# A change to a kernel

A Trainium2 kernel in raw Bass. Each change is traced through the code before it is run; then its result is given, and at the end why.

## The inputs

From the reference program:

~~~python
D_MODEL = 1024
BATCH = 1
SEQ = 256
DEPTH = 1
N_RET_HEADS = 8
RET_HEAD_DIM = D_MODEL // N_RET_HEADS
RET_WIDTH = N_RET_HEADS * RET_HEAD_DIM
RET_CHUNK = 128
ROPE_BASE = 10000.0
CONV_WIDTH = D_MODEL
CONV_GROUPS = 8
CONV_K = 3
FFN_HIDDEN = -(-8 * D_MODEL // (3 * 256)) * 256
EPS = 1e-6
N_MOD = 6
IN_SPLITS = [RET_WIDTH, RET_WIDTH, RET_WIDTH, RET_WIDTH,
             CONV_WIDTH, CONV_WIDTH, CONV_WIDTH,
             D_MODEL, D_MODEL]
IN_COLS = sum(IN_SPLITS)
DEPTH_2 = 2
CHUNK = 64
N_MIXERS = 2
N_RWKV = (DEPTH_2 + 1) // 2
N_MLSTM = DEPTH_2 // 2
NEG = -1e30
RW_HEAD = 64
RW_HEADS = D_MODEL // RW_HEAD
LORA_W = 64
LORA_A = 64
LORA_G = 160
RW_SEGS = (D_MODEL, LORA_W, D_MODEL, D_MODEL, LORA_A, LORA_G)
RW_IN = sum(RW_SEGS)
GN_EPS = 64e-5
ML_HEADS = 8
ML_QK = D_MODEL // 2 // ML_HEADS
ML_V = D_MODEL // ML_HEADS
ML_QKW = 2 * ML_HEADS * ML_QK
ML_VW = ML_HEADS * ML_V
ML_IN = ML_QKW + 2 * ML_VW + 2 * ML_HEADS
CONV_W = 4
GATE_CAP = 15.0
def setup_inputs(seed=0):
    out = dict(first_inputs(seed))
    for name, value in second_inputs(seed + 1).items():
        if name != "x":
            out[name + "_2"] = value
    return out
def setup_inputs(seed=0):
    import zlib
    import numpy as np
    out = dict(_drawn_inputs(seed))
    spreads = {}
    factors = {'ada_b': 3.178,
     'norm_mix_g': 8.0,
     'norm_ffn_g': 64.0,
     'final_norm_g': 2.8,
     'rw_w2_2': 8.0,
     'rw_a0_2': 8.0,
     'rw_k_k_2': 46.748,
     'rw_k_a_2': 23.237,
     'rw_gn_w_2': 31.853,
     'rw_gn_b_2': 64.0,
     'ml_conv_b_2': 8.0,
     'ml_b_i_2': 64.0,
     'ml_hn_w_2': 35.489,
     'ret_w_out': 4.312}
    for name, (base, spread) in spreads.items():
        noise = np.random.default_rng([zlib.crc32(name.encode()), seed]).standard_normal(out[name].shape)
        drawn = base * np.exp(spread * noise) if base else spread * noise
        out[name] = __import__('jax').numpy.asarray(drawn.astype(out[name].dtype))
    for name, factor in factors.items():
        out[name] = (out[name] * factor).astype(out[name].dtype)
    return out
~~~

## The kernel

This version passes the check below. Parts that the changes do not touch are left out, as marked.

~~~python
from contextlib import ExitStack
import concourse.bass as bass
import numpy as np
from concourse import mybir
F32 = mybir.dt.float32
F32R = mybir.dt.float32r
I32 = mybir.dt.int32
ALU = mybir.AluOpType
ACT = mybir.ActivationFunctionType
P = 128
D = 1024
T = 256
NF = D // P
PLANE = NF * T
FFN = 2816
NH = FFN // P
EPS = 1e-6
GN_EPS = 64e-5
KAPPA = float(np.exp(-0.5))
CH = 64
LEVELS = 5
CAP = 15.0
RING = 4
KT = 4
COLS = 512
SLOT = KT * COLS
NPLANES = 15
C_ID, C_ONE, C_BLK, C_MASK, C_LVL = 0, 128, 256, 384, 640
C_CAUS = C_LVL + 128 * (LEVELS + 1)
C_FREQ = C_CAUS + P
C_ZERO = C_FREQ + 2
NCONST = C_ZERO + 64
TWO_PI = (6.28125, 0.0019350051879882812, 3.019916050561733e-07)
VECS = [("c", 8), ("c_2", 8), ("ada_b", 48), ("ada_b_2", 96), ("norm_mix_g", 8), ("norm_ffn_g", 8),
# ... lines 35 to 37 left out
VOFF = {}
# ... lines 39 to 42 left out
NVEC = _n
# ... lines 44 to 69 left out
def build(nc, d):
    ctx = ExitStack()
    with ctx:
        def sb(name, shape, dt=F32):
            return ctx.enter_context(nc.sbuf_tensor(name, shape, dt))
        sems = {}
        def S(name):
            if name not in sems:
                sems[name] = ctx.enter_context(nc.semaphore(name))
            return sems[name]
# ... lines 80 to 82 left out
        X = sb("X", [P, NF, T])
        cst = sb("cst", [P, NCONST])
# ... lines 85 to 95 left out
        for first, n in ((0, 1), (1, 1), (2, 1), (3, 1), (4, 1), (5, 1), (2, 3), (5, 3)):
            with ExitStack() as at_plane:
                if first:
                    at_plane.enter_context(nc.sbuf_tensor(f"below{first}_{n}", [P, first, PLANE], F32))
                parts_r[first, n] = at_plane.enter_context(nc.sbuf_tensor(f"parts{first}_{n}", [P, n, PLANE], F32R))
        arena = sb("arena", [P, NPLANES, PLANE])
        acc = [ctx.enter_context(nc.psum_tensor(f"acc{b}", [P, 1024], F32)) for b in range(2)]
        aux = [ctx.enter_context(nc.psum_tensor(f"aux{b}", [P, 512], F32)) for b in range(4)]
        def pl(i):
            return arena[:, i, :].rearrange("p (f t) -> p f t", t=T)
        def plr(i):
            return parts_r[i, 1][:, 0, :].rearrange("p (f t) -> p f t", t=T)
        def bcast(ap, n):
            return ap.rearrange("p (a t) -> p a t", a=1).to_broadcast([ap.shape[0], n, ap.shape[1]])
        def cc(o, n=P):
            return cst[:, o:o + n]
        def V(name, i=0, n=1, rows=P):
            return vec[0:rows, VOFF[name] + i:VOFF[name] + i + n]
        ident, ones, blk = cc(C_ID), cc(C_ONE), cc(C_BLK)
        block = ctx.enter_context(nc.Block())
        acc_jobs, aux_jobs = {}, {}
        def wait_filled(e, kind, name):
            a, n = (acc_jobs, 2) if kind == "acc" else (aux_jobs, 4)
            a = a[name]
            e.wait_ge(S(f"{kind}_filled{a % n}"), a // n + 1)
            return (acc if kind == "acc" else aux)[a % n]
        def drained(kind, name):
            a, n = (acc_jobs, 2) if kind == "acc" else (aux_jobs, 4)
            return S(f"{kind}_drained{a[name] % n}")
        def wait_drained(e, kind, name):
            a, n = (acc_jobs, 2) if kind == "acc" else (aux_jobs, 4)
            a = a[name]
            e.wait_ge(S(f"{kind}_drained{a % n}"), a // n + 1)
# ... lines 129 to 134 left out
        def add_slot(kind, dst, srcs):
            slots.append((kind, dst, srcs))
            return len(slots) - 1
        def landed(e, j):
            n = sum(len(slots[i][2]) for i in range(j % RING, j + 1, RING))
            e.wait_ge(S(f"w_landed{j % RING}"), 16 * n)
        def rows_of(w, k0, n, c0, ncols):
            return (P, 0, n, ncols, w[k0 * P:(k0 + n) * P, c0:c0 + ncols].rearrange("(k p) n -> p k n", p=P))
        def ada_half():
            g, half = len(ada_slots) // 2, len(ada_slots) % 2
            if g < 36:
                w = (d["ada_w"][0], d["ada_w_2"][0], d["ada_w_2"][1])[g // 12]
                ada_slots.append(add_slot("ada", None, [rows_of(w, KT * half, KT, (g % 12) * COLS, COLS)]))
        def ahead(name, n):
            j, n_split = job_last[name], 0
            while j + 1 < min(len(slots), job_last[name] + RING) and n_split < n:
                j += 1
                n_split += slots[j][0] == "split"
            return j
        NO_ADA = ("ga", "gb", "co", "ro", "mo", "wl", "al", "w2", "a2", "gl", "g2", "gt")
        ADA_TWICE = ("fu00", "fu01", "fu10", "fu11")
        N_FIRST = 4
        def ada_sum(g):
            return arena[:, 10, COLS * g:COLS * (g + 1)] if g < N_FIRST else adaacc[:, :]
        A_IN, B_IN = (0, 1), (2, 3)
        HID_HI, HID_LO = 2, 5
        AR = arena[:, 4:6, :].rearrange("p a n -> p (a n)").rearrange("p (f g r t) -> p f g r t", f=NF, g=2, r=2)
        MM = arena[:, 11:15, :].rearrange("p a n -> p (a n)").rearrange("p (h q) -> p h q", q=512)
        TI = arena[:, 2, :].rearrange("p (h t) -> p h t", t=P)
        TT = arena[:, 3, :].rearrange("p (h t) -> p h t", t=P)
        NM = arena[:, 1, 0:1024].rearrange("p (b n) -> p b n", n=512)
        UU = arena[:, 1, 1024:2048].rearrange("p (b n) -> p b n", n=512)
        BTOK, KTOK = arena[:, 9, 0:1024], arena[:, 9, 1024:2048]
        XSA = arena[:, 2, 0:1024]
        SAT = arena[:, 2, 1024:2048]
# ... lines 170 to 176 left out
        gts = arena[0:NF, 8, 0:2048].rearrange("p (b t) -> p b t", t=T)
        dbuf = arena[:, 9, 0:1920].rearrange("p (b t) -> p b t", t=384)
        ebuf = arena[:, 10, 0:1024].rearrange("p (b t) -> p b t", t=T)
        silug = arena[:, 8, :].rearrange("p (b m t) -> p b m t", b=2, t=T)
        prod = arena[:, 9, :].rearrange("p (b m t) -> p b m t", b=2, t=T)
        def hid(base):
            return parts_r[base, 3][:, :, :].rearrange("p a n -> p (a n)")[:, 0:NH * T].rearrange(
                "p (f t) -> p f t", t=T)
        def tok(plane):
            return arena[:, plane, :].rearrange("p (g n) -> p g n", g=2)
        FW = [512] * 5 + [256]
        def level_steps(lv):
            steps = [("u", 0), ("u", 1), ("v", 0), ("u", 2), ("v", 1), ("t", 0), ("u", 3), ("v", 2), ("t", 1),
                     ("v", 3), ("t", 2), ("t", 3)]
            return [st for st in steps if lv < LEVELS or st[0] != "t"]
        @block.tensor
        def _(pe):
            FILLER = 7
            n_used, n_hi_used, n_in, n_h = [0], [0], [0], [0]
            def begin(kind, name):
                jobs, n = (acc_jobs, 2) if kind == "acc" else (aux_jobs, 4)
                a = jobs[name] = len(jobs)
                if a >= n:
                    pe.wait_ge(S(f"{kind}_drained{a % n}"), a // n)
                return (acc if kind == "acc" else aux)[a % n], S(f"{kind}_filled{a % n}"), a // n + 1
            def mm(out, lhsT, rhs, start, stop):
                return pe.matmul(out, lhsT, rhs, start=start, stop=stop, skip_group_check=True)
            def ada_reduce(g):
                ps, filled, _ = begin("aux", f"ada{g}")
                pe.wait_ge(S("ada_summed"), g + 1)
                for m in range(4):
                    last = mm(ps[:, m:m + 1], ada_sum(g)[:, m * P:(m + 1) * P], ones[:, 0:1], m == 0, True)
                last.then_inc(filled, 1)
            def new_input(n=NF):
                base = n_in[0]
                n_in[0] += n
                return lambda k: pe.wait_ge(S("in_ready"), base + k + 1)
            def parts_input():
                base = n_h[0]
                n_h[0] += NF
                return (lambda k: pe.wait_ge(S("h_hi"), base + k + 1)), new_input()
            streamed = []
            def stream(name, w, c0, ncols, nk, x_hi, x_lo, ready=None, tiles=None, srcs=None, reuse=None,
                       before_end=None, filler=0):
                tiles = tiles or [(m * P, P, m) for m in range(ncols // P)]
                todo = []
                if reuse is not None:
                    todo = [(0, nk, reuse)]
                else:
                    for k0 in range(0, nk, KT if ncols > 256 else 8):
                        n = min(KT if ncols > 256 else 8, nk - k0)
                        src = srcs if srcs else [rows_of(w, k0, n, c0, ncols)]
                        todo.append((k0, n, add_slot("split" if x_lo is not None else "raw", None, src)))
                        if name in ADA_TWICE and k0 == 0:
                            ada_half()
                ps, filled, nth = begin("acc", name)
                for i in range(filler):
                    mm(ps[:, 0:T], ones, cst[:, 0:T], True, True)
                after_job[name] = []
                def reduce_ready(before):
                    while 2 * len(streamed) + 1 < len(ada_slots) and ada_slots[2 * len(streamed) + 1] < before:
                        g = len(streamed)
                        streamed.append(g)
                        ada_reduce(g)
                        after_job[name].append(g)
                for k0, n, j in todo:
                    if x_lo is not None:
                        q = len(split_of)
                        split_of.append(j)
                        pe.wait_ge(S("w_hi"), q + 1)
                        w_h, w_l = whi[:, q % 2, :], wlo[:, q % 2, :]
                        if isinstance(ready, tuple):
                            parts = [(w_h, (x_hi,), ready[0]), (w_l, (x_hi,), None), (w_h, (x_lo,), ready[1])]
                        else:
                            parts = [(w_h, (x_hi, x_lo), ready), (w_l, (x_hi,), None)]
                    else:
                        landed(pe, j)
                        parts = [(ring[:, j % RING, :], (x_hi,), ready)]
                    for i, (wt, xs, wait) in enumerate(parts):
                        if i == 1:
                            if len(parts) == 2:
                                n_hi_used[0] += 1
                                last.then_inc(S("w_hi_used"), 1)
                                hi_used.append((S("w_hi_used"), n_hi_used[0]))
                            reduce_ready(j)
                            if before_end and k0 + n == nk:
                                before_end()
                            pe.wait_ge(S("w_split"), q + 1)
                        for i_m, (off, wd, m) in enumerate(tiles):
                            for k in range(n):
                                if wait and i_m == 0:
                                    wait(k0 + k)
                                rows = P if not srcs or k < len(srcs) - 1 else srcs[-1][0]
                                for x in xs:
                                    o = k * ncols + off
                                    last = mm(ps[0:wd, m * T:(m + 1) * T], wt[0:rows, o:o + wd],
                                              x[0:rows, k0 + k, :],
                                              k0 + k == 0 and i == 0 and x is xs[0] and m % 2 == 0,
                                              k0 + k == nk - 1 and i == len(parts) - 1)
                    if k0 + n < nk:
                        n_used[0] += 1
                        last.then_inc(S("w_used"), 1)
                        end = (S("w_used"), n_used[0])
                    else:
                        last.then_inc(filled, 1)
                        end = (filled, nth)
                    if x_lo is not None and len(parts) == 3:
                        hi_used.append(end)
                    if x_lo is not None:
                        used.append(end)
                    else:
                        freed[j] = end
                job_last[name] = max(j for _, _, j in todo)
                reduce_ready(job_last[name])
                if name[0:2] not in NO_ADA:
                    ada_half()
                return todo[-1][2]
            def norm(i, fs=range(NF)):
                if fs[0] == 0:
                    norm_ps[0] = begin("aux", f"norm{i}")[0:2]
                ps, filled = norm_ps[0]
                for f in fs:
                    pe.wait_ge(S("sq_ready"), NF * i + f + 1)
                    last = mm(ps[:, 0:T], ones, pl(14)[:, f, :], f == 0, f == NF - 1)
                if fs[-1] == NF - 1:
                    last.then_inc(filled, 1)
            norm_ps = [None]
            first_half, second_half = range(NF // 2), range(NF // 2, NF)
            def sums(name, sem, lhsT, plane, j):
                ps, filled, _ = begin("aux", f"{name}{j}")
                pe.wait_ge(S(sem), j + 1)
                mm(ps[:, :], lhsT, arena[:, plane, 512 * j:512 * (j + 1)], True, True).then_inc(filled, 1)
            def to_tokens(name, plane, g, b, waits):
                ps, filled, _ = begin("aux", f"{name}{g}{b}")
                waits()
                for m in range(4):
                    last = pe.matmul(ps[:, m * P:(m + 1) * P], pl(plane)[:, 4 * b + m, g * P:(g + 1) * P], ident,
                                     is_transpose=True, start=m == 0, stop=True, skip_group_check=True)
                last.then_inc(filled, 1)
            def ffn(l, wg, cg, wu, cu, wd, next_norm):
                x = (plr(0), plr(1))
                r = parts_input()
                for c, n in enumerate(FW):
                    stream(f"fg{l}{c}", wg, cg + COLS * c, n, NF, *x, ready=r if c == 0 else None,
                           filler=FILLER if c == 0 else 0)
                    stream(f"fu{l}{c}", wu, cu + COLS * c, n, NF, *x)
                r = new_input(NH)
                for c in range(2):
                    stream(f"fd{l}{c}", wd, COLS * c, COLS, NH, hid(HID_HI), hid(HID_LO), ready=r if c == 0 else None,
                           before_end=(lambda: norm(next_norm, first_half)) if c == 1 else None)
                norm(next_norm, second_half)
            def pair(name, w, c0, planes, ready=None, next_norm=None, filler=0):
                for c in range(2):
                    stream(f"{name}{c}", w, c0 + COLS * c, COLS, NF, plr(planes[0]), plr(planes[1]),
                           ready=ready if c == 0 else None, filler=filler if c == 0 else 0,
                           before_end=(lambda: norm(next_norm, first_half)) if next_norm and c == 1 else None)
                if next_norm:
                    norm(next_norm, second_half)
            for half in range(2 * N_FIRST):
                ada_half()
            pe.wait_ge(S("cst_in"), 16)
            for g in range(N_FIRST):
                if g == N_FIRST - 2:
                    norm(0)
                streamed.append(g)
                ada_reduce(g)
            w_in = d["w_in"][0]
            pair("q", w_in, 0, A_IN, parts_input())
            pe.wait_ge(S("cst_in"), 32)
            pair("k", w_in, D, A_IN)
            pair("v", w_in, 2 * D, A_IN)
            pair("g", w_in, 3 * D, A_IN)
            for g in range(2):
                for b in range(2):
                    to_tokens("vt", 4, g, b, lambda: wait_drained(pe, "acc", f"v{b}"))
            pair("b", w_in, 4 * D, A_IN)
            def ret_scores(h):
                ps, filled, _ = begin("aux", f"rs{h}")
                pe.wait_ge(S("roped"), 2)
                mm(ps[:, 0:T], pl(3)[:, h, 0:P], pl(2)[:, h, :], True, True)
                mm(ps[:, T:T + P], pl(3)[:, h, P:T], pl(2)[:, h, P:T], False, True).then_inc(filled, 1)
            def weighted(name, h, w, vplane, sem, n, den):
                ps, filled, _ = begin("aux", f"{name}{h}")
                pe.wait_ge(S(sem), n)
                last = mm(ps[:, 0:T], tok(vplane)[:, 0, h * P:(h + 1) * P], w[:, 0:T], True, False)
                last = mm(ps[:, P:T], tok(vplane)[:, 1, h * P:(h + 1) * P], w[:, T:T + P], False, True)
                if den:
                    last = mm(ps[:, T:2 * T], ones, w[:, 0:T], False, False)
                    last = mm(ps[:, T + P:2 * T], ones, w[:, T:T + P], False, True)
                last.then_inc(filled, 1)
            def ret_y(h):
                if h == 0:
                    for g in range(2):
                        for b in range(2):
                            wait_drained(pe, "aux", f"vt{g}{b}")
                weighted("ry", h, pbuf[:, h % 2, :], 5, "ret_w", h + 1, False)
            ret_scores(0)
            ret_scores(1)
            for n, (c0, nm) in enumerate([(5, "c"), (6, "u")]):
                for c in range(2):
                    stream(f"{nm}{c}", w_in, c0 * D + COLS * c, COLS, NF, plr(0), plr(1))
                    h = 2 * (2 * n + c)
                    ret_y(h)
                    ret_y(h + 1)
                    if h + 2 < NF:
                        ret_scores(h + 2)
                        ret_scores(h + 3)
            stream("ga0", w_in, 7 * D, COLS, NF, plr(0), plr(1))
            for h in range(NF):
                wait_drained(pe, "aux", f"ry{h}")
            for j in range(4):
                sums("rmean", "ry_all", ones, 13, j)
            stream("ga1", w_in, 7 * D + COLS, COLS, NF, plr(0), plr(1))
            for j in range(4):
                sums("rvar", "ret_sq", ones, 14, j)
            pair("gb", w_in, 8 * D, A_IN)
            pair("co", d["conv_w_out"][0], 0, B_IN, parts_input())
            pair("ro", d["ret_w_out"][0], 0, A_IN, parts_input())
            pair("mo", d["mix_w_out"][0], 0, B_IN, new_input(), 1)
            ffn(0, d["ffn_w_gate"][0], 0, d["ffn_w_up"][0], 0, d["ffn_w_down"][0], 2)
            norm(3)
            w_in = d["rw_w_in_2"][0]
            def small(name, w, c0, ncols, x, ready, tiles):
                stream(name, w, c0, ncols, NF, x, None, ready=ready, tiles=tiles)
            small("wl", w_in, D, 64, pl(0), new_input(), [(0, 64, 0)])
            small("al", w_in, 3 * D + 64, 64, pl(1), new_input(), [(0, 64, 0)])
            four = lambda c: [(c * COLS + m * P, P, m) for m in range(4)]
            for nm, src, w, x in (("w2", "wl", d["rw_w2_2"][0], lora[:, 0:1, :]),
                                  ("a2", "al", d["rw_a2_2"][0], lora[:, 1:2, :]),
                                  ("g2", "gl", d["rw_g2_2"][0], lora[:, 2:4, :])):
                if nm == "g2":
                    pair("r", w_in, 0, (0, 1), new_input())
                    pair("kk", w_in, D + 64, (4, 5), new_input())
                    small("gl", w_in, 3 * D + 128, 160, pl(14), new_input(), [(0, P, 0), (P, 32, 1)])
                    for j in range(4):
                        sums("kkn", "kk_sq", blk, 3, j)
                wait_drained(pe, "acc", src)
                if nm == "g2":
                    srcs = [(P, 0, 1, D, w[0:P, :].rearrange("(k p) n -> p k n", k=1)),
                            (32, D, 1, D, w[P:P + 32, :].rearrange("(k p) n -> p k n", k=1))]
                    nk = 2
                else:
                    srcs = [(64, 0, 1, D, w.rearrange("(k p) n -> p k n", k=1))]
                    nk = 1
                j = stream(nm + "0", w, 0, D, nk, x, None, tiles=four(0), srcs=srcs)
                stream(nm + "1", w, 0, D, nk, x, None, tiles=four(1), srcs=srcs, reuse=j)
            for j in range(4):
                sums("bon", "rk_ready", blk, 11, j)
            pair("vv", w_in, 2 * D + 64, (0, 1), new_input())
            for g in range(2):
                for b in range(2):
                    to_tokens("wt", 11, g, b, lambda: wait_drained(pe, "acc", f"vv{b}"))
            rows = [slice(0, 64), slice(64, 128)]
            bh, kh = pl(7), pl(10)
            for g in range(2):
                gs = slice(g * P, (g + 1) * P)
                for h in range(16):
                    f, i = h // 2, h % 2
                    ps, filled, _ = begin("aux", f"m{g}{h}")
                    if h == 0 and g == 0:
                        pe.wait_ge(S("hats"), 8)
                    mm(ps[:, 0:T], bh[rows[i], f, gs], AR[rows[i], f, g, :, :], True, True)
                    mm(ps[:, T:2 * T], kh[rows[i], f, gs], AR[rows[i], f, g, :, :], False, True).then_inc(filled, 1)
                for b in range(4):
                    ps, filled, _ = begin("aux", f"t{g}{b}")
                    pe.wait_ge(S("tt_ready"), (LEVELS + 1) * 4 * g + b + 1)
                    for m in range(4):
                        last = pe.matmul(ps[:, m * P:(m + 1) * P], TT[:, 4 * b + m, :], ident, is_transpose=True,
                                         start=m == 0, stop=True, skip_group_check=True)
                    last.then_inc(filled, 1)
                for nm, src in (("bt", 7), ("kt", 10)):
                    for b in range(2):
                        to_tokens(nm, src, g, b, lambda: None)
                for lv in range(1, LEVELS + 1):
                    for kind, b in level_steps(lv):
# ... lines 452 to 458 left out
                        for m in range(4):
                            o = ps[:, m * P:(m + 1) * P]
                            if kind == "u":
                                last = mm(o, NM[:, n % 2, m * P:(m + 1) * P], TI[:, 4 * b + m, :], m == 0, True)
                            elif kind == "v":
                                last = mm(o, UU[:, n % 2, m * P:(m + 1) * P], TT[:, 4 * b + m, :], m == 0, True)
                            else:
                                last = pe.matmul(o, TT[:, 4 * b + m, :], ident, is_transpose=True, start=m == 0,
                                                 stop=True, skip_group_check=True)
                        last.then_inc(filled, 1)
                yps, yfilled, _ = begin("acc", f"y{g}")
                for c in range(2):
# ... lines 471 to 473 left out
                    for f in range(NF):
                        mm(yps[:, f * P + 64 * c:f * P + 64 * c + 64], state[:, f, :], AR[:, f, g, 1, cs],
                           f % 4 == 0 and c == 0, False)
                    for b in range(2):
# ... lines 478 to 483 left out
                        for m in range(4):
                            f = 4 * b + m
                            mm(ps[cs, m * P:(m + 1) * P], AR[:, f, g, 0, cs], state[:, f, :], m == 0, False)
                            for i in range(2):
                                o = m * P + 64 * i
                                last = mm(ps[cs, o:o + 64], MM[:, 2 * f + i, T + 64 * c:T + 64 * c + 64],
                                          tok(0)[:, g, f * P + 64 * i:f * P + 64 * i + 64], False, True)
                        last.then_inc(filled, 1)
                    for b in range(2):
                        ps, filled, _ = begin("aux", f"sa{n}{b}")
                        wait_drained(pe, "aux", f"x{n}{b}")
                        for m in range(8):
                            h = 8 * b + m
                            last = mm(ps[cs, 64 * m:64 * m + 64], TT[cs, h, cs], XSA[cs, 64 * h:64 * h + 64],
                                      m == 0, True)
                        last.then_inc(filled, 1)
                    for b in range(2):
# ... lines 501 to 506 left out
                        for m in range(4):
                            f = 4 * b + m
                            fs = slice(f * P, (f + 1) * P)
                            mm(ps[:, m * P:(m + 1) * P], BTOK[cs, fs], SAT[cs, fs], m == 0, False)
                            last = mm(ps[:, m * P:(m + 1) * P], KTOK[cs, fs], tok(0)[cs, g, fs], False, True)
                        last.then_inc(filled, 1)
                for h in range(16):
                    f, i = h // 2, h % 2
                    o = yps[rows[i], f * P:(f + 1) * P]
                    mm(o, SAT[:, 64 * h:64 * h + 64], MM[:, h, P:2 * P], False, False)
                    last = mm(o, tok(0)[:, g, 64 * h:64 * h + 64], MM[:, h, 3 * P:4 * P], False, True)
                last.then_inc(yfilled, 1)
            wait_drained(pe, "acc", "y1")
# ... lines 520 to 541 left out
            def ml_num(h):
                if h == 0:
                    for g in range(2):
                        for b in range(2):
                            wait_drained(pe, "aux", f"mt{g}{b}")
                weighted("nd", h, dbuf[:, 3 + h % 2, :], 6, "ml_w", h + 1, True)
            for h in range(NF):
                ps, filled, _ = begin("aux", f"gb{h}")
                mm(ps[:, :], selm[:, h, :], gts[:, 4:6, :].rearrange("p a t -> p (a t)"), True, True)\
                    .then_inc(filled, 1)
                ps, filled, _ = begin("aux", f"ms{h}")
                pe.wait_ge(S("ml_act"), NF)
                rr = rows[h % 2]
                q, k = pl(3)[rr, h // 2, :], pl(3)[rr, 4 + h // 2, :]
                mm(ps[:, 0:T], k[:, 0:P], q, True, True)
                mm(ps[:, T:T + P], k[:, P:T], q[:, P:T], False, True).then_inc(filled, 1)
                if h >= 1:
                    ml_num(h - 1)
            ml_num(NF - 1)
            for j in range(4):
                sums("msq", "ml_sq", ones, 12, j)
            pair("lo", d["ml_w_out_2"][0], 0, A_IN, parts_input(), 6, 2 * FILLER)
            ffn(2, gu[1], 0, gu[1], FFN, d["ffn_w_down_2"][1], 7)
        @block.scalar
        def _(act):
            count = {}
            def do(ins, sig="act_step"):
                count[sig] = count.get(sig, 0) + 1
                last[0] = sig
                ins.then_inc(S(sig), 1)
            last = [None]
            def fence(sig=None):
                act.wait_ge(S(sig or last[0]), count[sig or last[0]])
            f_ = act.activation
            split_at = [0]
            def pump(upto):
                while split_at[0] < len(split_of) and split_of[split_at[0]] <= upto:
                    q = split_at[0]
                    j = split_of[q]
                    _, _, srcs = slots[j]
                    n = sum(s[2] * s[3] for s in srcs)
                    landed(act, j)
                    if q >= 2:
                        act.wait_ge(*hi_used[q - 2])
                        act.wait_ge(S("w_split"), q - 1)
                    f_(whi[:, q % 2, 0:n], ring[:, j % RING, 0:n], ACT.Copy).then_inc(S("w_hi"), 1)
                    split_at[0] += 1
            def job(name):
                pump(ahead(name, 2))
            def drain(kind, name, out, in_, func, last=True, **kw):
                ins = f_(out, in_, func, **kw)
                if last:
                    ins.then_inc(drained(kind, name), 1)
                else:
                    do(ins)
            def drain4(name, plane, c, func):
                job(name)
                ps = wait_filled(act, "acc", name)
                drain("acc", name, arena[:, plane, 1024 * c:1024 * (c + 1)], ps[:, :], func)
            def squares(i, fs):
                if fs[0] == NF // 2 or len(fs) == NF:
                    load_table(ACT.Sqrt)
                for f in fs:
                    if i:
                        act.wait_ge(S("x_ready"), NF * (i - 1) + f + 1)
                    do(f_(pl(14)[:, f, :], X[:, f, :], ACT.Square), "sq_ready")
            def last_pair(name, i):
                job(f"{name}0")
                squares(i, range(NF // 2))
                job(f"{name}1")
                squares(i, range(NF // 2, NF))
            def norm(i):
                ps = wait_filled(act, "aux", f"norm{i}")
                drain("aux", f"norm{i}", rs[:, :], ps[:, 0:T], ACT.Sqrt, scale=1.0 / D, bias=EPS)
            scaled = [0]
            def shift(l, which, val, planes, sig="h_hi"):
                for f in range(NF):
                    act.wait_ge(S("h_scaled"), NF * scaled[0] + f + 1)
                    out = plr(planes[0])[:, f, :] if planes else pl(val)[:, f, :]
                    do(f_(out, pl(val)[:, f, :], ACT.Identity,
                          bias=mods[:, l, 24 * which + f:24 * which + f + 1]), sig)
                scaled[0] += 1
            def highs(plane, val):
                for f in range(NF):
                    n_val[0] += 1
                    act.wait_ge(S("val_ready"), n_val[0])
                    do(f_(plr(plane)[:, f, :], pl(val)[:, f, :], ACT.Copy), "h_hi")
            n_val = [0]
            def load_table(func):
                do(f_(tiny[:, :], cst[:, C_ONE:C_ONE + 1], func))
            def head_inverse(name, plane, scale, eps):
                for j in range(4):
                    ps = wait_filled(act, "aux", f"{name}{j}")
                    drain("aux", f"{name}{j}", arena[:, plane, 512 * j:512 * (j + 1)], ps[:, :], ACT.Ln,
                          scale=scale, bias=eps)
                for j in range(4):
                    act.wait_ge(drained("aux", f"{name}{j}"), aux_jobs[f"{name}{j}"] // 4 + 1)
                    quarter = arena[:, plane, 512 * j:512 * (j + 1)]
                    do(f_(quarter, quarter, ACT.Exp, scale=-0.5), "head_inv")
            def ffn(l, i):
                for c, n in enumerate(FW):
                    job(f"fg{l}{c}")
                    ps = wait_filled(act, "acc", f"fg{l}{c}")
                    if c >= 2:
                        act.wait_ge(S("prod_ready"), len(FW) * l + c - 1)
                    drain("acc", f"fg{l}{c}", silug[:, c % 2, 0:n // P, :].rearrange("p m t -> p (m t)"),
                          ps[:, 0:2 * n], ACT.Silu)
                    job(f"fu{l}{c}")
                last_pair(f"fd{l}", i)
            act.dma_start(posi, d["positions"].partition_broadcast(P)).then_inc(S("pos_in"), 16)
            act.wait_ge(S("vec_in"), 16)
            do(f_(silu_c[:, :], vec[:, 0:16], ACT.Silu), "c_ready")
            act.wait_ge(S("cst_in"), 16)
            act.wait_ge(S("x_in"), 16)
            squares(0, range(NF))
            norm(0)
            pump(2 * N_FIRST + 1)
            shift(0, 0, 13, A_IN)
            act.wait_ge(S("angles"), 2)
            do(f_(sinb, sinb, ACT.Sin), "trig")
            do(f_(cosb, cosb, ACT.Sin), "trig")
            act.dma_start(arena[:, 11:13, :].rearrange("p a n -> p (a n)")[:, 0:NF * 384], d["dec"])\
                .then_inc(S("dec_in"), 16)
            for nm, plane, func in (("q", 2, ACT.Copy), ("k", 3, ACT.Copy), ("v", 4, ACT.Copy), ("g", 6, ACT.Silu),
                                    ("b", 7, ACT.Copy)):
                for c in range(2):
                    drain4(f"{nm}{c}", plane, c, func)
            def tokens(name, g, b, dst):
                ps = wait_filled(act, "aux", f"{name}{g}{b}")
                drain("aux", f"{name}{g}{b}", dst[:, 512 * b:512 * (b + 1)], ps[:, :], ACT.Copy)
            def ret_drain(h):
                ps = wait_filled(act, "aux", f"ry{h}")
                drain("aux", f"ry{h}", pl(13)[:, h, :], ps[:, 0:T], ACT.Copy)
            for n in range(4):
                if n < 2:
                    drain4(f"c{n}", 8, n, ACT.Copy)
                else:
                    job(f"u{n - 2}")
                ret_drain(2 * n)
                ret_drain(2 * n + 1)
            drain4("ga0", 9, 0, ACT.Sigmoid)
            for j in range(4):
                act.wait_ge(S("ret_c"), j + 1)
                do(f_(arena[:, 14, 512 * j:512 * (j + 1)], arena[:, 13, 512 * j:512 * (j + 1)], ACT.Square), "ret_sq")
            drain4("ga1", 9, 1, ACT.Sigmoid)
            load_table(ACT.Ln)
            head_inverse("rvar", 14, 1.0 / P, EPS)
            drain4("gb0", 10, 0, ACT.Sigmoid)
            job("gb1")
            highs(2, 7)
            drain4("gb1", 10, 1, ACT.Sigmoid)
            highs(0, 6)
            for nm in ("co", "ro"):
                for c in range(2):
                    job(f"{nm}{c}")
            last_pair("mo", 1)
            norm(1)
            shift(0, 1, 13, A_IN)
            ffn(0, 2)
            norm(2)
            squares(3, range(NF))
            norm(3)
            shift(1, 0, 2, None, "h_whole")
            for nm, rws, b, func in (("wl", 64, 0, ACT.Tanh), ("al", 64, 1, ACT.Copy)):
                job(nm)
                ps = wait_filled(act, "acc", nm)
                drain("acc", nm, lora[0:rws, b, :], ps[0:rws, 0:T], func)
            for nm, bias, plane in (("w2", "rw_w0_2", 6), ("a2", "rw_a0_2", 7)):
                for c in range(2):
                    job(f"{nm}{c}")
                    ps = wait_filled(act, "acc", f"{nm}{c}")
                    for m in range(4):
# ... lines 714 to 718 left out
            for j in range(4):
                act.wait_ge(S("kk_raw"), 2 * j + 2)
                do(f_(arena[:, 3, 512 * j:512 * (j + 1)], arena[:, 2, 512 * j:512 * (j + 1)], ACT.Square), "kk_sq")
            job("gl")
            ps = wait_filled(act, "acc", "gl")
            do(f_(lora[:, 2, :], ps[:, 0:T], ACT.Sigmoid))
# ... lines 725 to 747 left out
            def turn(name, g, b):
                ps = wait_filled(act, "aux", name)
                drain("aux", name, TI[:, 4 * b:4 * b + 4, :].rearrange("p h t -> p (h t)"), ps[:, :], ACT.Copy)
# ... lines 751 to 847 left out
        def _(dve):
            count = {}
            def do(ins, sig="dve_step"):
                count[sig] = count.get(sig, 0) + 1
                last[0] = sig
                ins.then_inc(S(sig), 1)
                return count[sig]
            last = [None]
            def fence(sig=None):
                dve.wait_ge(S(sig or last[0]), count[sig or last[0]])
# ... lines 858 to 861 left out
            def pump(upto):
                while at[0] <= min(upto, len(slots) - 1):
                    j = at[0]
                    kind, _, srcs = slots[j]
                    if kind == "split":
                        q = n_split[0]
                        n = sum(s[2] * s[3] for s in srcs)
                        dve.wait_ge(S("w_hi"), q + 1)
                        if q >= 2:
                            dve.wait_ge(*used[q - 2])
                        tt(wlo[:, q % 2, 0:n], ring[:, j % RING, 0:n], whi[:, q % 2, 0:n].bitcast(F32),
                           ALU.subtract).then_inc(S("w_split"), 1)
                        freed[j] = (S("w_split"), q + 1)
                        n_split[0] += 1
                    elif kind == "ada":
                        g, half = n_ada[0] // 2, n_ada[0] % 2
                        cs = silu_c[:, (0 if g < 12 else 8) + KT * half:][:, 0:KT]
                        if g == 0 and half == 0:
                            dve.wait_ge(S("c_ready"), 1)
                        landed(dve, j)
                        if half == 0 and g > N_FIRST:
                            wait_filled(dve, "aux", f"ada{g - 1}")
                        for k in range(KT):
                            w = ring[:, j % RING, k * COLS:(k + 1) * COLS]
                            if half == 0 and k == 0:
                                last_ada[0] = (S("dve_step"), do(ts(ada_sum(g), w, cs[:, 0:1], None, ALU.mult)))
                                continue
                            dve.wait_ge(*last_ada[0])
                            sig = "dve_step" if k < KT - 1 else ("ada_half", "ada_summed")[half]
                            n = do(stt(out=ada_sum(g), in0=w, scalar=cs[:, k:k + 1], in1=ada_sum(g),
                                       op0=ALU.mult, op1=ALU.add), sig)
                            last_ada[0] = (S(sig), n)
                        freed[j] = last_ada[0]
                        n_ada[0] += 1
                    at[0] += 1
            last_ada = [None]
            def ada_finish(g):
                ps = wait_filled(dve, "aux", f"ada{g}")
                l, c = g // 12, 4 * (g % 12)
                b = V("ada_b", c, 4) if l == 0 else V("ada_b_2", 48 * (l - 1) + c, 4)
                tt(mods[:, l, c:c + 4], ps[:, 0:4], b, ALU.add).then_inc(drained("aux", f"ada{g}"), 1)
                ada_done[0] = g
            ada_done = [-1]
            def job(name):
                pump(ahead(name, 1))
            def done(name):
                for g in after_job[name]:
                    ada_finish(g)
                pump(ahead(name, 2))
            def mod(l, i, f=0, n=1):
                g = 12 * l + (8 * i + f + n - 1) // 4
                assert g <= ada_done[0], (l, i, g, ada_done[0])
                return mods[:, l, 8 * i + f:8 * i + f + n]
            def mods_ready(l, i):
                g = 12 * l + (8 * i + 7) // 4
                assert g <= ada_done[0]
                wait_drained(dve, "aux", f"ada{g}")
            def plane_input(planes, plane, fs=range(NF)):
                hi, lo, val = plr(planes[0]), plr(planes[1]), pl(plane)
                n = do(cp(hi[:, fs[0], :], val[:, fs[0], :]))
                for f in fs:
                    m = n
                    if f != fs[-1]:
                        n = do(cp(hi[:, f + 1, :], val[:, f + 1, :]))
                    dve.wait_ge(S("dve_step"), m)
                    do(tt(lo[:, f, :], val[:, f, :], hi[:, f, :].bitcast(F32), ALU.subtract), "in_ready")
                fence()
            def lows(plane, val):
                for f in range(NF):
                    dve.wait_ge(S("h_hi"), n_highs[0] * NF + f + 1)
                    do(tt(plr(plane + 1)[:, f, :], pl(val)[:, f, :], plr(plane)[:, f, :].bitcast(F32), ALU.subtract),
                       "in_ready")
                n_highs[0] += 1
            def norm_scale(i):
                wait_drained(dve, "aux", f"norm{i}")
                do(dve.reciprocal(rs[:, :], rs[:, :]))
                fence()
# ... lines 939 to 961 left out
            def head_center(name, plane, n, sig):
                for j in range(4):
                    ps = wait_filled(dve, "aux", f"{name}mean{j}")
                    y = arena[:, plane, 512 * j:512 * (j + 1)]
                    stt(out=y, in0=ps[:, :], scalar=-1.0 / n, in1=y, op0=ALU.mult, op1=ALU.add)\
                        .then_inc(drained("aux", f"{name}mean{j}"), 1)
            n_head_inv = [0]
            def head_inv_ready():
                n_head_inv[0] += 1
                dve.wait_ge(S("head_inv"), n_head_inv[0])
            def update_x(name, l, i):
                for c in range(2):
                    job(f"{name}{c}")
                    ps = wait_filled(dve, "acc", f"{name}{c}")
                    for m in range(4):
# ... lines 977 to 985 left out
            def dve_drained(name):
                dve.wait_ge(S("x_ready"), count["x_ready"])
                dve.sem_inc(drained("acc", name), 1)
            def ffn(l, ml, mw):
                for c, n in enumerate(FW):
                    job(f"fg{l}{c}")
                    done(f"fg{l}{c}")
                    job(f"fu{l}{c}")
                    wait_drained(dve, "acc", f"fg{l}{c}")
                    ps = wait_filled(dve, "acc", f"fu{l}{c}")
                    pr = prod[:, c % 2, 0:n // P, :]
                    tt(pr.rearrange("p m t -> p (m t)"), ps[:, 0:2 * n],
                       silug[:, c % 2, 0:n // P, :].rearrange("p m t -> p (m t)"), ALU.mult)\
                        .then_inc(drained("acc", f"fu{l}{c}"), 1)
                    wait_drained(dve, "acc", f"fu{l}{c}")
                    o = slice(4 * c, 4 * c + n // P)
                    k = do(cp(hid(HID_HI)[:, o, :], pr), "prod_ready")
                    dve.wait_ge(S("prod_ready"), k)
                    for m in range(n // P):
                        do(tt(hid(HID_LO)[:, 4 * c + m, :], pr[:, m, :],
                              hid(HID_HI)[:, 4 * c + m, :].bitcast(F32), ALU.subtract), "in_ready")
                    done(f"fu{l}{c}")
                update_x(f"fd{l}", ml, mw)
            def skip(names):
                for n in names:
                    job(n)
                    done(n)
            pump(2 * N_FIRST - 3)
# ... lines 1014 to 1017 left out
            for g in range(N_FIRST - 2, N_FIRST):
                ada_finish(g)
            norm_mod(0, 0, 0, "norm_mix_g", 13, A_IN)
            pump(2 * N_FIRST + 1)
            dve.wait_ge(S("pos_in"), 16)
            dve.wait_ge(S("cst_in"), 32)
            scr = pl(9)
            do(cp(scr[:, 0, :], posi))
            fence()
            do(ts(scr[:, 0, :], scr[:, 0, :], cc(C_FREQ, 1), None, ALU.mult))
            fence()
            for dst, quarter in ((sinb, 0.0), (cosb, 0.25)):
                n = scr[:, 1, :]
                do(ts(n, scr[:, 0, :], float(1 / (2 * np.pi)), quarter, ALU.mult, ALU.add))
                fence()
                do(ts(n, n, 12582912.0, None, ALU.add))
                fence()
                do(ts(n, n, 12582912.0, None, ALU.subtract))
                fence()
                src = scr[:, 0, :]
                for part in TWO_PI:
                    do(stt(out=dst, in0=n, scalar=-part, in1=src, op0=ALU.mult, op1=ALU.add))
                    fence()
                    src = dst
                if quarter:
                    do(ts(dst, dst, float(np.pi / 2), None, ALU.add))
                    fence()
                do(ts(dst, dst, 3.1415925, -3.1415925, ALU.min, ALU.max), "angles")
            dve.wait_ge(S("trig"), 2)
            do(ts(sinb, sinb, cc(C_FREQ + 1, 1), None, ALU.mult))
            fence()
            def rope(plane, nm):
                for c in range(2):
                    wait_drained(dve, "acc", f"{nm}{c}")
                t, tmp = pl(plane), pl(14)
                for a, b in ((slice(0, 64), slice(64, 128)), (slice(64, 128), slice(0, 64))):
                    do(tt(tmp[a, :, :], t[b, :, :], bcast(sinb[b, :], NF), ALU.mult))
                fence()
                do(tt(t, t, bcast(cosb, NF), ALU.mult))
                fence()
                do(tt(t, t, tmp, ALU.add), "roped")
                fence("roped")
            skip(["q0", "q1", "k0"])
            rope(2, "q")
            skip(["k1", "v0"])
            rope(3, "k")
            skip(["v1", "g0", "g1"])
            for g in range(2):
                for b in range(2):
                    ps = wait_filled(dve, "aux", f"vt{g}{b}")
                    cp(tok(5)[:, g, 512 * b:512 * (b + 1)], ps[:, :]).then_inc(drained("aux", f"vt{g}{b}"), 1)
            skip(["b0", "b1"])
            def ret_weights(h):
                ps = wait_filled(dve, "aux", f"rs{h}")
                if h >= 2:
                    wait_filled(dve, "aux", f"ry{h - 2}")
                tt(pbuf[:, h % 2, :], ps[:, 0:384], dec[:, h, :], ALU.mult).then_inc(drained("aux", f"rs{h}"), 1)
                wait_drained(dve, "aux", f"rs{h}")
                dve.sem_inc(S("ret_w"), 1)
# ... lines 1077 to 1079 left out
            for n in range(4):
                nm = f"c{n}" if n < 2 else f"u{n - 2}"
                job(nm)
                if n >= 2:
                    c = n - 2
# ... lines 1085 to 1089 left out
                if n < 3:
                    ret_weights(2 * n + 2)
                    ret_weights(2 * n + 3)
            job("ga0")
            done("ga0")
            for h in range(NF):
# ... lines 1096 to 1098 left out
            for j in range(4):
                wait_drained(dve, "aux", f"rmean{j}")
                dve.sem_inc(S("ret_c"), 1)
            job("ga1")
            done("ga1")
            for c in range(2):
# ... lines 1105 to 1107 left out
            for f in range(NF):
# ... lines 1109 to 1115 left out
                if f == 1:
                    job("gb0")
                if f == 3:
                    done("gb0")
                if f == 5:
                    job("gb1")
            lows(2, 7)
            done("gb1")
# ... lines 1124 to 1132 left out
            for c in range(2):
                job(f"co{c}")
                wait_drained(dve, "acc", f"gb{c}")
                ps = wait_filled(dve, "acc", f"co{c}")
# ... lines 1137 to 1139 left out
            for c in range(2):
                job(f"ro{c}")
                ps = wait_filled(dve, "acc", f"ro{c}")
                o = arena[:, 9, 1024 * c:1024 * (c + 1)]
# ... lines 1144 to 1163 left out
            def mixed(i, plane, sig="in_ready"):
                for f in range(NF):
                    do(stt(out=pl(plane)[:, f, :], in0=xx[:, f, :], scalar=V("rw_mix_2", 8 * i + f), in1=hf[:, f, :],
                           op0=ALU.mult, op1=ALU.add), sig)
# ... lines 1168 to 1344 left out
            G = lambda i: gts[:, i, :]
# ... lines 1346 to 1421 left out
        def _(sp):
            sp.dma_start(vec[:, :], d["vec"]).then_inc(S("vec_in"), 16)
            for j, (kind, _, srcs) in enumerate(slots):
                if j == 1:
                    sp.dma_start(cst[:, 0:C_BLK], d["cst"][:, 0:C_BLK]).then_inc(S("cst_in"), 16)
                if j == 2 * N_FIRST - 4:
                    sp.dma_start(X[:, :, :], d["x"]).then_inc(S("x_in"), 16)
                if j == 2 * N_FIRST + 3:
                    sp.dma_start(cst[:, C_BLK:], d["cst"][:, C_BLK:]).then_inc(S("cst_in"), 16)
                if j >= RING:
                    sp.wait_ge(*freed[j - RING])
# ... lines 1433 to 1439 left out
_VEC_NAMES = [n for n, _ in VECS]
_BIG = ["positions", "ada_w", "w_in", "ret_w_out", "conv_w_out", "mix_w_out", "ffn_w_gate", "ffn_w_up", "ffn_w_down",
        "ada_w_2", "rw_w_in_2", "rw_w2_2", "rw_a2_2", "rw_g2_2", "rw_w_out_2", "ml_w_in_2", "ml_b_i_2", "ml_b_f_2",
        "ml_w_out_2", "ffn_w_gu_2", "ffn_w_down_2"]
def kernel(**inputs):
# ... lines 1445 to 1453 left out
    for n, a in arrays.items():
        d[n] = nc.dram_tensor(f"in_{n}", a.shape, mybir.dt.from_np(a.dtype), kind="ExternalInput").ap()
    d["out"] = nc.dram_tensor("out_y", (P, NF, T), F32, kind="ExternalOutput").ap()
# ... lines 1457 to 1461 left out
~~~

## The check

Each version is built for the chip and then run in the instruction-level simulator with its race detector on. The run must end, and the outputs must be finite and agree with the reference within bounds. A version can fail by a data race, a semaphore race, a deadlock, NaN or inf, wrong values, a read of memory that it has not written, or a refusal by the build. The simulator fills memory that was never written with NaN and refuses most reads of bytes that still belong to an earlier tile.

## Change 1, to the kernel above

~~~diff
--- before.py
+++ after.py
@@ -201,6 +201,9 @@
                 return (acc if kind == "acc" else aux)[a % n], S(f"{kind}_filled{a % n}"), a // n + 1
             def mm(out, lhsT, rhs, start, stop):
                 return pe.matmul(out, lhsT, rhs, start=start, stop=stop, skip_group_check=True)
+            def keep_busy(ps, n):
+                for i in range(n):
+                    mm(ps[:, 0:T], ones, cst[:, 0:T], True, True)
             def ada_reduce(g):
                 ps, filled, _ = begin("aux", f"ada{g}")
                 pe.wait_ge(S("ada_summed"), g + 1)
@@ -230,8 +233,7 @@
                         if name in ADA_TWICE and k0 == 0:
                             ada_half()
                 ps, filled, nth = begin("acc", name)
-                for i in range(filler):
-                    mm(ps[:, 0:T], ones, cst[:, 0:T], True, True)
+                keep_busy(ps, filler)
                 after_job[name] = []
                 def reduce_ready(before):
                     while 2 * len(streamed) + 1 < len(ada_slots) and ada_slots[2 * len(streamed) + 1] < before:
@@ -291,10 +293,11 @@
                 if name[0:2] not in NO_ADA:
                     ada_half()
                 return todo[-1][2]
-            def norm(i, fs=range(NF)):
+            def norm(i, fs=range(NF), filler=0):
                 if fs[0] == 0:
                     norm_ps[0] = begin("aux", f"norm{i}")[0:2]
                 ps, filled = norm_ps[0]
+                keep_busy(ps, filler)
                 for f in fs:
                     pe.wait_ge(S("sq_ready"), NF * i + f + 1)
                     last = mm(ps[:, 0:T], ones, pl(14)[:, f, :], f == 0, f == NF - 1)
@@ -394,18 +397,18 @@
             pair("ro", d["ret_w_out"][0], 0, A_IN, parts_input())
             pair("mo", d["mix_w_out"][0], 0, B_IN, new_input(), 1)
             ffn(0, d["ffn_w_gate"][0], 0, d["ffn_w_up"][0], 0, d["ffn_w_down"][0], 2)
-            norm(3)
+            norm(3, filler=FILLER)
             w_in = d["rw_w_in_2"][0]
-            def small(name, w, c0, ncols, x, ready, tiles):
-                stream(name, w, c0, ncols, NF, x, None, ready=ready, tiles=tiles)
-            small("wl", w_in, D, 64, pl(0), new_input(), [(0, 64, 0)])
+            def small(name, w, c0, ncols, x, ready, tiles, filler=0):
+                stream(name, w, c0, ncols, NF, x, None, ready=ready, tiles=tiles, filler=filler)
+            small("wl", w_in, D, 64, pl(0), new_input(), [(0, 64, 0)], 3 * FILLER)
             small("al", w_in, 3 * D + 64, 64, pl(1), new_input(), [(0, 64, 0)])
             four = lambda c: [(c * COLS + m * P, P, m) for m in range(4)]
             for nm, src, w, x in (("w2", "wl", d["rw_w2_2"][0], lora[:, 0:1, :]),
                                   ("a2", "al", d["rw_a2_2"][0], lora[:, 1:2, :]),
                                   ("g2", "gl", d["rw_g2_2"][0], lora[:, 2:4, :])):
                 if nm == "g2":
-                    pair("r", w_in, 0, (0, 1), new_input())
+                    pair("r", w_in, 0, (0, 1), new_input(), filler=FILLER)
                     pair("kk", w_in, D + 64, (4, 5), new_input())
                     small("gl", w_in, 3 * D + 128, 160, pl(14), new_input(), [(0, P, 0), (P, 32, 1)])
                     for j in range(4):
@@ -657,6 +660,7 @@
             norm(0)
             pump(2 * N_FIRST + 1)
             shift(0, 0, 13, A_IN)
+            job("q0")
             act.wait_ge(S("angles"), 2)
             do(f_(sinb, sinb, ACT.Sin), "trig")
             do(f_(cosb, cosb, ACT.Sin), "trig")
@@ -1042,6 +1046,8 @@
                 if quarter:
                     do(ts(dst, dst, float(np.pi / 2), None, ALU.add))
                     fence()
+                else:
+                    job("q0")
                 do(ts(dst, dst, 3.1415925, -3.1415925, ALU.min, ALU.max), "angles")
             dve.wait_ge(S("trig"), 2)
             do(ts(sinb, sinb, cc(C_FREQ + 1, 1), None, ALU.mult))
~~~

### Trace

**Step 1. The hunks in order.**
- `keep_busy(ps, n)` is new. It issues n matmuls of `ones` against `cst[:, 0:T]` into `ps[:, 0:T]`.
- `stream` calls `keep_busy(ps, filler)` instead of its own loop. The target is an `acc` tensor, and the instructions are the same.
- `norm` gains `filler=0` and calls `keep_busy` on its `aux` bank before the `sq_ready` waits.
- `norm(3, filler=FILLER)` gives 7 matmuls, `small("wl", ...)` gets 21, and `pair("r", ...)` gets 7.
- ACT calls `job("q0")` after `shift(0, 0, 13, A_IN)`, before its wait on `angles`. This touches `whi`, `w_hi`, ring slots.
- DVE calls `job("q0")` in the `quarter == 0.0` trip, before the clamp that increments `angles`. This touches `adaacc`, `wlo`, `w_split`, ring slots.

**Step 2. Are the filler operands written and legal?** `cst[:, 0:T]` is columns 0 to 255, and `ones` is columns 128 to 255. SP loads `cst[:, 0:C_BLK]`, with C_BLK = 256, and PE executes `pe.wait_ge(S("cst_in"), 16)` before its first reduction. The second constant DMA starts at column 256. Both operands are F32 in SBUF, and 256 fp32 output columns are 1 KiB, inside one 2 KiB bank. All new calls come after that wait.

**Step 3. Can the `norm(3)` filler hit a bank someone is still reading, or spoil the sum?** `fs[0] == 0`, so `begin` runs first and waits for `aux_drained{a % 4}` at a // 4, which covers the previous user. The 7 writes follow on the same engine, whose matmuls complete in program order. Then f = 0 runs with start true over the same 128 partitions and columns 0 to 255. The Trainium skill's PSUM page says such a matmul clears the written bits over the bank and overwrites. The middle f = 4 accumulates, and f = 7 carries `last.then_inc(filled, 1)`. ACT cannot read earlier, because it waits for `filled`. Split calls such as `norm(next_norm, second_half)` keep filler 0, so no filler lands mid-sum.

**Step 4. `wl`: 128 filler rows but only 64 result rows.** `begin("acc", name)` waits for the drain, then 21 matmuls set bits on partitions 0 to 127 of the first bank. The stream writes `ps[0:64, 0:T]`. Its first matmul has k0 + k == 0, i == 0 and m == 0, so start is true, and quadrants 0 and 1 are cleared. ACT reads only `ps[0:rws, 0:T]`, which is 64 rows. Do the bits left on rows 64 to 127 harm a later job? `w2` uses full 128-row tiles with start at m = 0 and m = 2. `gl` begins with a 128-row m = 0 tile whose first matmul clears the whole bank before m = 1 writes 32 rows without start. The y job starts at f % 4 == 0 with all rows. No printed job inherits these bits.

**Step 5. `pair("r")`.** `pair` already has a `filler` parameter and applies it for c = 0 only. `r0` enters through `begin`, fills 7 times, then starts anew at m = 0 and m = 2. Bank 1 is untouched by the filler and gets its own start at m = 2.

**Step 6. Which slots does the early ACT `job("q0")` pump?** The first 8 slots are ada (0 to 7). `q0` has split slots 8 and 9, slot 10 is ada, `q1` has 11 and 12, slot 13 is ada. `job_last["q0"]` = 9, and the limit is 9 + 4 = 13. `ahead("q0", 2)` walks 10, 11, 12 and returns 12. Slots 8 and 9 (q = 0, 1) are done by `pump(2 * N_FIRST + 1)`, so the new call handles q = 2 and q = 3.

**Step 7. Can ACT block there for ever?** For q = 2 it needs slot 11 landed, `hi_used[0]` and `w_split` >= 1. The first q0 stream call has a tuple `ready`, so there are three parts and `hi_used[0]` is `w_used` >= 1. For q = 3 it needs slot 12 landed, `hi_used[1]` = `acc_filled0` >= 1, and `w_split` >= 2. So all of `q0` must finish on PE. PE needs `h_hi` up to 8, which `shift` has issued on ACT ahead of this call. It needs `in_ready` up to 8, from `norm_mod`, which DVE issues before its `pump(9)`. It needs `w_hi` 2, already issued, and `w_split` 2, from DVE `pump(9)`. None of these depends on `angles` or `trig`. `norm_mod` is partly left out, but its place on DVE does not move. `reduce_ready` adds nothing, since with four streamed groups 9 < 8 is false.

**Step 8. Do the DMAs arrive?** Slot 11 waits for `freed[7]`, an ada slot of group 3; DVE must have summed it before `ada_finish(3)`, which precedes `norm_mod`. Slot 12 waits for `freed[8]` = `w_split` >= 1, met at the latest when `pump(9)` is done. The second constant DMA is issued at j == 11, before that slot's wait. SP never waits for `angles`.

**Step 9. DVE `job("q0")`.** `ahead("q0", 1)` returns 11. Slot 10 is ada with g = 4, half 0. The guard `g > N_FIRST` is false, and `adaacc` has no earlier group. Its wait is `landed(10)`, which needs `freed[6]`, already given. The first k overwrites through `ts`; k = 1 to k = 3 each wait for `last_ada`. Slot 11 has q = 2: it waits for `w_hi` >= 3 and `used[0]` = `w_used` >= 1. Had ACT still waited for `angles` >= 2 first, this would be a cycle; ACT's new call issues that copy before the wait, so the order is ACT copy, DVE split, clamp, `angles`. ACT's q = 3 needs only `w_split` 2, which precedes this DVE call, so no cycle returns that way.

**Step 10. Does the inserted work break a fence around the clamp?** The last range-reduction `stt` is followed by `fence()` inside its loop, before the `else`. So `dst` is complete before the pump changes `last[0]`. The next trip's first `do(ts(n, ...))` resets `last[0]` to `dve_step` and fences on its full count. The variable `n` inside `pump` is local. The definitions of `sinb`, `cosb`, `posi`, `adaacc` are left out; no printed line shows them overlapping.

**Step 11. Buffer reuse and later calls.** `whi[:, 0]` is rewritten only after PE's first `q0` chunk and DVE split 1; `whi[:, 1]` after all of `q0` and split 2. `wlo[:, 0]` waits for `w_used` 1. Slot 15 would need `freed[11]` = `w_split` 3, so `w_landed3` cannot pass 48 before both readers use it. The later `job("q0")` calls are no-ops because `split_at` and `at` persist. `done("q0")` takes DVE to 12 as before, and `after_job["q0"]` is empty, so the `mod` asserts see the same `ada_done`.

**Step 12. Weighing.** No fault follows. The riskiest new access is DVE's wait for `w_hi` >= 3 ahead of `angles`; it is closed by ACT's `job("q0")` standing before `act.wait_ge(S("angles"), 2)`. The filler writes are closed by `begin` and by the start flag of each first real matmul. The forecast is a pass, with residual doubt only in the left-out allocations.

Verdict before the run: it passes the check (chance of passing: 94 in 100).

### Result

The version passed the check.

## Why change 1 passed

A near version deadlocked:

~~~text
DeadlockException: Deadlock detected!
simulate(): machine quiescent with 44 timeline(s) still parked — deadlock:
  core 0 I-11558: parked on SemWait { wait: SyncWait { sync_type: semaphore, id: 148, ant_name: Some("angles"), wait_mode: sem_ge_imm, wait_value: Some(2), wait_reg: None }, receive_overhead_ns: 8 }
  core 0 I-13108: parked on SemWait { wait: SyncWait { sync_type: semaphore, id: 168, ant_name: Some("mm_ready"), wait_mode: sem_ge_imm, wait_value: Some(4), wait_reg: None }, receive_overhead_ns: 35 }
[cut]
~~~

From that version to this one:

~~~diff
--- before.py
+++ after.py
@@ -661,4 +661,5 @@
             pump(2 * N_FIRST + 1)
             shift(0, 0, 13, A_IN)
+            job("q0")
             act.wait_ge(S("angles"), 2)
             do(f_(sinb, sinb, ACT.Sin), "trig")
~~~

The fragile place is the DVE `job("q0")` added in the `quarter` 0.0 trip, before the clamp that gives the first `angles` increment. `ahead("q0", 1)` returns 11, so DVE splits slot 11 with q = 2 and executes `dve.wait_ge(S("w_hi"), q + 1)`, a wait for 3. Only the ACT `pump` increments `w_hi`, and `pump(2 * N_FIRST + 1)` supplies just 2.

The added ACT `job("q0")` stands before `act.wait_ge(S("angles"), 2)` and pumps to slot 12, copying q = 2 and 3. Besides the waits for slots 11 and 12 to land, its waits, `w_used` 1, `acc_filled0` 1, and `w_split` 1 and 2, come from the two q0 chunks and the earlier DVE pumping. None needs `angles`.

The near version lacks only that ACT line. There ACT waits for `angles` 2 before its third copy, while DVE waits for that copy before giving `angles`. The message shows I-11558 parked on `angles` with value 2, as this cycle predicts. The DVE partner's wait on `w_hi` is likely among the cut lines. The `mm_ready` wait for 4 is likely downstream. The rule comes from the code: each engine's waits block its later instructions.

On a chip. No chip run of this version is shown, and a pass in the simulator leaves that open.

The trace in hindsight. The forecast was right. Step 9 decided it, naming the exact cycle of the near version, and steps 6 to 8 closed its other end. Recounted: slots 8, 9 for q0, 10 ada, 11, 12 for q1; `ahead` returns 12 for ACT and 11 for DVE; `w_landed3` is 3 × 16 = 48 at slot 11. Steps 7 and 8 leaned on left-out lines: `norm_mod` for `in_ready`, and the early DVE pumping for `freed[7]`. Step 10 left the allocations of `sinb`, `cosb` and `adaacc` open. The pass shows that the schedule ends and the values agree in the simulator.

To carry over. When a pump of shared work is moved ahead of an increment on one engine, check that the engine supplying its input issues that supply before waiting on that same increment, comparing the last slot each side reaches.
